# A change to a kernel

A Trainium2 kernel in raw Bass. Each change is traced through the code before it is run; then its result is given, and at the end why.

## The inputs

From the reference program:

~~~python
D_MODEL = 1024
BATCH = 1
SEQ = 512
DEPTH = 2
N_MIXERS = 2
N_POOL_GROUPS = 4
POOL_GROUP = D_MODEL // N_POOL_GROUPS
POOL_WINDOWS = (2, 4, 8, 16)
N_HEADS = 16
QK_NOPE = 64
QK_ROPE = 32
V_HEAD = 64
Q_LORA = D_MODEL // 4
KV_LORA = D_MODEL // 8
ROPE_THETA = 10000.0
D_FF = 11 * D_MODEL // 4
Q_BLOCK = 128
EPS = 1e-6
N_MOD = 9
N_POOL_LAYERS = (DEPTH + 1) // 2
N_MLA_LAYERS = DEPTH // 2
ATTN_SCALE = (QK_NOPE + QK_ROPE) ** -0.5
HEAD_DIM = 64
SB_HEADS = 8
SB_WIDTH = SB_HEADS * HEAD_DIM
NSA_HEADS = 8
NSA_KV_HEADS = 2
NSA_GROUP = NSA_HEADS // NSA_KV_HEADS
NSA_WIDTH = NSA_HEADS * HEAD_DIM
NSA_KV_WIDTH = NSA_KV_HEADS * HEAD_DIM
NSA_BRANCHES = 3
CMP_LEN = 32
CMP_STRIDE = 16
CMP_HIDDEN = 256
SEL_BLOCK = 64
SEL_TOP_N = 8
WINDOW = 512
NORM_EPS = 1e-6
FORCED_BONUS = 1e4
NEG_INF = -1e30
N_IN = 4 * SB_WIDTH + NSA_WIDTH + 6 * NSA_KV_WIDTH + NSA_BRANCHES * NSA_HEADS + NSA_WIDTH + 2 * D_MODEL
_drawn_inputs = setup_inputs
def setup_inputs(seed=0):
    out = dict(first_inputs(seed))
    for name, value in second_inputs(seed + 1).items():
        if name != "x":
            out[name + "_2"] = value
    return out
def setup_inputs(seed=0):
    import zlib
    import numpy as np
    out = dict(_drawn_inputs(seed))
    spreads = {}
    factors = {'pool_b': 3.956,
     'mla_q_norm': 6.183,
     'norm_g_2': 8.0,
     'q_norm_g_2': 8.0,
     'k_norm_g_2': 8.0,
     'cmp_pe_2': 8.0,
     'cmp_b1_2': 8.0}
    for name, (base, spread) in spreads.items():
        noise = np.random.default_rng([zlib.crc32(name.encode()), seed]).standard_normal(out[name].shape)
        drawn = base * np.exp(spread * noise) if base else spread * noise
        out[name] = __import__('jax').numpy.asarray(drawn.astype(out[name].dtype))
    for name, factor in factors.items():
        out[name] = (out[name] * factor).astype(out[name].dtype)
    return out
~~~

## The kernel

This version passes the check below. Parts that the changes do not touch are left out, as marked.

~~~python
from contextlib import ExitStack
import numpy as np
import concourse.bass as bass
from concourse import mybir
ALU = mybir.AluOpType
ACT = mybir.ActivationFunctionType
AXX = mybir.AxisListType.X
F32 = mybir.dt.float32
F32R = mybir.dt.float32r
I32 = mybir.dt.int32
P = 128
D = 1024
S = 512
# ... lines 14 to 28 left out
        self.sem, self.values, self.planned, self.given = sem, {}, 0, 0
# ... lines 30 to 37 left out
    def at(self, label):
        return self.values[label]
    def give(self, instruction, label):
        self.given += 1
        assert self.values[label] == self.given, (label, self.values[label], self.given)
        instruction.then_inc(self.sem, 1)
# ... lines 44 to 46 left out
class Chain:
    def __init__(self, engine, sem):
        self.engine, self.sem, self.n = engine, sem, 0
    def link(self, instruction):
        instruction.then_inc(self.sem, 1)
        self.n += 1
    def sync(self):
        self.engine.wait_ge(self.sem, self.n)
    def step(self, instruction):
        self.link(instruction)
        self.sync()
class Columns:
    def __init__(self):
        self.at, self.n = {}, 0
    def add(self, name, n):
        self.at[name] = self.n
# ... lines 63 to 73 left out
def kernel_program(nc, stream, ada, xT, params, consts, constsr, pool_band, mla_rope, rope_cst,
                   pos, w2, held, out, NU):
    col = param_columns()
    with ExitStack() as ctx:
        top = [(nc.sbuf_base + 63) // 64 * 64]
        def at(name, shape, dt=F32):
            size = 4 * int(np.prod(shape[1:]))
            made = nc.alloc_sbuf_tensor_at(name, shape, dt, offset=top[0])
            top[0] += (size + 31) // 32 * 32
            return made
        x_base = top[0]
        X = at("X", [P, NC, S])
        keys_hi = nc.alloc_sbuf_tensor_at("keys_hi", [P, 2, 2, S], F32R, offset=x_base)
        keys_lo = nc.alloc_sbuf_tensor_at("keys_lo", [P, 2, 2, S], F32R, offset=x_base + 16 * S)
# ... lines 88 to 92 left out
        std_base = top[0]
# ... lines 94 to 96 left out
        ta_base = top[0]
# ... lines 98 to 115 left out
        top[0] = h_base
        y_ffn = at("y_ffn", [P, NC, S])
        top[0] = h_base
        pt2_hi = at("pt2_hi", [P, 2, 4, S], F32R)
        pt2_lo = at("pt2_lo", [P, 2, 4, S], F32R)
        top[0] = region
        a_hi = at("a_hi", [P, NF, S], F32R)
        a_lo = at("a_lo", [P, NF, S], F32R)
        ada_first = nc.alloc_sbuf_tensor_at("ada_first", [P, 2 * NC, D], F32, offset=region)
        ada_raw = at("ada_raw", [P, 2, D])
        ada_acc = at("ada_acc", [P, D])
        top[0] = region
# ... lines 128 to 144 left out
        stage_loaded = sem("stage_loaded")
# ... lines 146 to 149 left out
        act_own, dve_own = sem("act_own"), sem("dve_own")
        prod = Signal(sem("products"))
# ... lines 152 to 165 left out
        part_hi = Signal(sem("part_hi"))
# ... lines 167 to 169 left out
        def bank(g):
            return psum[:, g % 4]
# ... lines 172 to 229 left out
        def plan_pool(L):
# ... lines 231 to 235 left out
            for pair in range(2):
# ... lines 237 to 256 left out
        def split_lo(dve, u, early=False):
# ... lines 258 to 260 left out
            dve.tensor_tensor(w_lo[:, u % RING], raw[:, u % RAW], w_hi[:, u % RING].bitcast(F32),
                              ALU.subtract).then_inc(lo_ready, 1)
# ... lines 263 to 266 left out
        def split_lo_loop(dve, i, per, u):
# ... lines 268 to 270 left out
            dve.tensor_tensor(w_lo[:, u % RING], raw[:, u % RAW], w_hi[:, u % RING].bitcast(F32),
                              ALU.subtract).then_inc(lo_ready, 1)
        def low_gpsimd(pool, u, i=None):
            pool.wait_ge(hi_ready, u + 1 if i is None else i * RING + (u + 1))
            pool.tensor_tensor(w_lo[:, u % RING], raw[:, u % RAW], w_hi[:, u % RING].bitcast(F32),
                               ALU.subtract).then_inc(lo_ready, 1)
# ... lines 277 to 285 left out
        def three_passes(pe, dst, weights, moving, first=True, last=True, skip=False):
            n, total = 0, 3 * len(weights)
            for wi, mi in ((0, 0), (1, 0), (0, 1)):
                for w, m in zip(weights, moving):
                    mm = pe.matmul(dst, w[wi], m[mi], start=(first and n == 0),
# ... lines 291 to 297 left out
        def chunks_of(hi, lo, ks):
            return [(hi[:, k], lo[:, k]) for k in ks]
        def free_bank(pe, g):
            pe.wait_ge(evac.sem, evac.at(("g", g - 4)))
        def dense_first(pe, L, u, g, units, lag=4):
# ... lines 303 to 346 left out
        def full_act(act, L, sources):
            for c, (src, wait) in enumerate(sources):
# ... lines 349 to 366 left out
        def pre_act(act, L, shift=None, between=None):
# ... lines 368 to 381 left out
        def low_dve(dve, L, c, shift):
            dve.wait_ge(part_hi.sem, part_hi.at((L, c)))
            if shift is None:
                op = dve.tensor_tensor(h_lo[:, c], tb[:, c % 2], h_hi[:, c].bitcast(F32), ALU.subtract)
            else:
                op = dve.scalar_tensor_tensor(out=h_lo[:, c], in0=tb[:, c % 2], scalar=mod[:, shift, c:c + 1],
                                              in1=h_hi[:, c].bitcast(F32), op0=ALU.add, op1=ALU.subtract)
            h_ready.give(op, (L, c))
        def column_dve(dve, own_order, to, gains, index, weight=1.0):
# ... lines 391 to 395 left out
        def pre_dve(dve, L, columns, shift=None):
# ... lines 397 to 402 left out
        def post_chunk_act(act, L, n, g, y, scale=1.0 / 32, bias=0.0):
# ... lines 404 to 419 left out
        def post_chunk_dve(dve, own_order, L, n, g, y):
# ... lines 421 to 437 left out
            else:
                own_order.step(product)
                added = dve.tensor_tensor(rstd[:], rstd[:], tb[:, 1], ALU.add)
                if L != "pool" and n < NC - 1:
                    own_order.link(added)
                    dve.wait_ge(sq_ready.sem, sq_ready.at(F) + 2 * n + 2)
                    own_order.link(dve.tensor_tensor(std[:], std[:], sq[:, 0], ALU.add))
# ... lines 445 to 492 left out
        def post_dve(dve, own_order, L, y, after, columns, shift, ahead):
# ... lines 494 to 508 left out
            def move(c):
                own_order.link(dve.tensor_tensor(ta[:, c % 2], y[:, c], psum[:, 6], ALU.mult))
# ... lines 511 to 639 left out
        def ffn_act(act, L, shift, segments):
# ... lines 641 to 648 left out
            def pair(i, q):
# ... lines 650 to 663 left out
            for q in range(2):
                pair(None, q)
            b = 2
            for times, j in segments:
                with act.Fori(0, times) as i:
                    for q in range(4):
                        pair(i, b + q)
# ... lines 671 to 682 left out
        def ffn_dve(dve, own_order, L, gains, mods, segments, j2):
# ... lines 684 to 691 left out
            def pair(i, q, j, rows):
# ... lines 693 to 707 left out
                f = slice(q, q + 1) if i is None else bass.ds(i * 4 + q, 1)
                dve.tensor_tensor(a_lo[:, f, :].rearrange("p a n -> p (a n)"), tb[:, s],
                                  a_hi[:, f, :].bitcast(F32).rearrange("p a n -> p (a n)"),
                                  ALU.subtract).then_inc(evac.sem, 1)
            for q in range(2):
                pair(None, q, None, ())
            b = 2
            for times, j in segments:
                with dve.Fori(0, times) as i:
                    for q in range(4):
                        pair(i, b + q, j, ADA_ROWS[q])
# ... lines 719 to 734 left out
        def pool_pe(pe, L):
            u, g = own[L, "u"], own[L, "g"]
            for group in range(4):
                pair, half = divmod(group, 2)
                s = (u + pair) % RING
                pe.wait_ge(lo_ready, u + pair + 1)
# ... lines 741 to 743 left out
                for t in range(4):
                    tok = slice(t * P, (t + 1) * P)
                    if half == 0:
                        free_bank(pe, g + 4 * pair + t)
                    mm = three_passes(pe, bank(g + 4 * pair + t)[:, 256 * half:256 * half + 256],
                                      [(h_hi[:, 2 * group + k, tok], h_lo[:, 2 * group + k, tok]) for k in range(2)],
                                      ws, first=(half == 0), last=(half == 1), skip=True)
                    if half == 1:
                        prod.give(mm, ("u", u + pair) if t == 3 else ("g", g + 4 * pair + t))
            g += 8
            pe.wait_ge(h_ready.sem, h_ready.at((L, "band")))
            for c in range(NC):
# ... lines 756 to 759 left out
                feat = slice(c * P, (c + 1) * P)
                for t in range(4):
# ... lines 762 to 769 left out
                    if t in (0, 3):
                        edge = slice(0, EDGE) if t == 0 else slice(S - EDGE, S)
# ... lines 772 to 776 left out
        def pool_act(act, L, before):
# ... lines 778 to 784 left out
            for n in range(8):
                if n == 4:
                    split_hi(act, u + 3)
                pair, t = divmod(n, 4)
                evac_split_act(act, g + n, z_hi[:, t, 512 * pair:512 * pair + 512])
# ... lines 790 to 794 left out
        def pool_dve(dve, own_order, L):
            b, scale = col.at["pool_b"], col.at["pool_scale"]
            post_columns(dve, own_order, L)
            own_order.link(dve.tensor_tensor(pool_col[:, 0], bcol[:], par[:, scale:scale + NC], ALU.mult))
# ... lines 799 to 801 left out
            edges = (slice(EDGE, 2 * EDGE), slice(P, P + EDGE))
            own_order.link(dve.tensor_tensor(band_lo[:, 0], band[:, 0, :, edges[0]],
                                             band_hi[:, 0, :, edges[0]].bitcast(F32), ALU.subtract))
            h_ready.give(dve.tensor_tensor(band_lo[:, 1], band[:, 2, :, edges[1]],
                                           band_hi[:, 2, :, edges[1]].bitcast(F32), ALU.subtract), (L, "band"))
            u, g = own[L, "u"], own[L, "g"]
            split_lo(dve, u + 2)
            for n in range(8):
                if n == 4:
                    split_lo(dve, u + 3)
                pair, t = divmod(n, 4)
                cols = slice(512 * pair, 512 * pair + 512)
# ... lines 814 to 857 left out
        def values_pe(pe, L, A, t, passes):
# ... lines 859 to 864 left out
            for n_pass in passes:
                wi, mi = ((0, 0), (1, 0), (0, 1))[n_pass]
                for j in range(n):
                    q, count = A["start"](t, j), n * n_pass + j
                    mm = pe.matmul(dst[:, q:S], A["values"](t, j)[wi],
                                   A["moving"](mi, t, P, j), start=(first and count == 0),
# ... lines 871 to 873 left out
        def softmax_act(act, L, A, extra):
            last = 4 * A["tasks"]
            def hi(k):
# ... lines 877 to 886 left out
            for k in range(last):
# ... lines 888 to 896 left out
                if k:
                    hi(k - 1)
                extra(act, "act", k, 1)
            hi(last - 1)
            extra(act, "act", last)
        def softmax_dve(dve, order, L, A, extra):
# ... lines 903 to 922 left out
            def lo(k):
# ... lines 924 to 927 left out
                turned_lo.give(dve.tensor_tensor(
                    A["place"](1, t, rows, n, i), psum[0:rows, 6 + k % 2, 0:n * P].rearrange("p (a n) -> p a n", n=P),
                    A["place"](0, t, rows, n, i).bitcast(F32), ALU.subtract), (L, k))
            extra(dve, "dve", -1)
            maximum(0)
            for k in range(last):
# ... lines 934 to 936 left out
                if k:
                    lo(k - 1)
                extra(dve, "dve", k, 1)
            lo(last - 1)
# ... lines 941 to 948 left out
        def evac_split_act(act, g, hi, factor=1.0):
            act.wait_ge(prod.sem, prod.at(("g", g)))
            evac_hi.give(act.activation(hi, bank(g), ACT.Copy, scale=factor), g)
        def evac_split_dve(dve, g, hi, lo, factor=1.0):
            dve.wait_ge(evac_hi.sem, evac_hi.at(g))
            evac.give(dve.scalar_tensor_tensor(out=lo, in0=bank(g), scalar=factor, in1=hi.bitcast(F32),
                                               op0=ALU.mult, op1=ALU.subtract), ("g", g))
        top[0] = region
# ... lines 957 to 971 left out
        top[0] = on_base
# ... lines 973 to 975 left out
        top[0] = sq_base
        kv_hi = at("kv_hi", [P, S], F32R)
        kv_lo = at("kv_lo", [P, S], F32R)
        top[0] = mla_end
# ... lines 980 to 1064 left out
        def mla_scores(pe, t, i, dst):
            q, ev = slice(i * P, (i + 1) * P), own["mla", "events"]
# ... lines 1067 to 1090 left out
        def mla_extra(L):
            def product(pe, kind, p):
# ... lines 1093 to 1100 left out
                else:
                    for j in range(4):
                        tok = slice(j * P, (j + 1) * P)
# ... lines 1104 to 1106 left out
            def heads(kind, p):
                hi, lo = (qt_hi, qt_lo) if kind == "q" else (kt_hi, kt_lo)
                return [(slice(64 * side, 64 * side + 64), (2 * p + side) % 4, hi, lo) for side in range(2)]
            def values_view(g):
                return bank(g).rearrange("p (a b n) -> p a b n", a=4, b=2)
            def high(act, kind, p):
# ... lines 1113 to 1127 left out
                else:
                    act.wait_ge(prod.sem, prod.at(("g", g)))
                    for side, (rows, slot, hi, _) in enumerate(heads(kind, p)):
                        op = act.activation(hi[rows, slot], bank(g)[rows], ACT.Copy,
                                            scale=ATTN_SCALE if kind == "q" else 1.0)
                    evac_hi.give(op, g)
            def low(dve, kind, p):
# ... lines 1135 to 1139 left out
                if kind == "v":
                    op = dve.tensor_tensor(vt_lo[:, p % 2, :, 0:3:2, :], values_view(g),
                                           vt_hi[:, p % 2, :, 0:3:2, :].bitcast(F32), ALU.subtract)
                else:
                    for rows, slot, hi, lo in heads(kind, p):
                        op = dve.scalar_tensor_tensor(out=lo[rows, slot], in0=bank(g)[rows],
                                                      scalar=ATTN_SCALE if kind == "q" else 1.0,
                                                      in1=hi[rows, slot].bitcast(F32), op0=ALU.mult,
                                                      op1=ALU.subtract)
# ... lines 1149 to 1221 left out
        def split_value_act(act, label, src, hi, factor=1.0):
            act.wait_ge(scaled.sem, scaled.at(label))
            part_hi.give(act.activation(hi, src, ACT.Copy, scale=factor), label)
        def split_value_dve(dve, label, src, hi, lo):
            dve.wait_ge(part_hi.sem, part_hi.at(label))
            h_ready.give(dve.tensor_tensor(lo, src, hi.bitcast(F32), ALU.subtract), label)
        def mla_act(act, order, L):
            u, g = own[L, "u"], own[L, "g"]
            def zeros(c):
                tile = (qt_hi, qt_lo, kt_hi, kt_lo)[c // 2]
                rows, first = ((slice(96, 128), 0), (slice(0, 32), 1))[c % 2]
# ... lines 1233 to 1252 left out
            for rows, first in ((slice(64, 96), 0), (slice(32, 64), 1)):
# ... lines 1254 to 1276 left out
        def mla_dve(dve, order, L):
# ... lines 1278 to 1299 left out
            dve.wait_ge(part_hi.sem, part_hi.at((L, "rot", "k")))
            for rows, first in ((slice(64, 96), 0), (slice(32, 64), 1)):
                op = dve.tensor_tensor(kt_lo[rows, first:4:2], tb[rows, 1:2].broadcast_to((32, 2, S)),
                                       kt_hi[rows, first:4:2].bitcast(F32), ALU.subtract)
            h_ready.give(op, (L, "rot", "k"))
            u, g = u + 4, g + 4
            for r in range(4):
                dve.wait_ge(prod.sem, prod.at(("g", g + r)))
                evac.give(dve.tensor_scalar(rotary(r), bank(g + r), ATTN_SCALE, None, ALU.mult), ("g", g + r))
            def by_cosine(r):
                dve.wait_ge(evac.sem, evac.at(("g", g + r)))
                dve.wait_ge(h_ready.sem, h_ready.at((L, "rot", r - 2 if r >= 2 else "k")))
                order.link(dve.tensor_tensor(tb[:, r % 2], rotary(r), mrope[:, 0], ALU.mult))
            def by_sine(r):
                dve.wait_ge(sums.sem, sums.at((L, "rot", r)))
                order.step(dve.tensor_tensor((std, rstd)[r % 2][:], psum[:, ROTARY_BANKS[r % 2]], mrope[:, 1],
                                             ALU.mult))
                scaled.give(dve.tensor_tensor(tb[:, r % 2], tb[:, r % 2], (std, rstd)[r % 2][:], ALU.add),
                            (L, "rot", r))
            for first in (0, 2):
                by_cosine(first)
                by_cosine(first + 1)
                by_sine(first)
                by_sine(first + 1)
                for r in (first, first + 1):
                    split_value_dve(dve, (L, "rot", r), tb[:, r % 2], qr_hi[:, r], qr_lo[:, r])
            dve.wait_ge(part_hi.sem, part_hi.at((L, "zeros")))
            softmax_dve(dve, order, L, mla_attention, mla_extra(L))
            u, g = own[L, "wo"], own[L, "wog"]
            split_lo(dve, u)
            split_lo(dve, u + 1)
            out_dve(dve, order, L, u, g, y_ffn)
            follow(dve, order, L, y_ffn)
        def out_dve(dve, order, L, u, g, y):
            post_columns(dve, order, L)
            for n in range(NC):
                split_lo(dve, u + n + LEAD)
                post_chunk_dve(dve, order, L, n, g, y)
        TAB = S + 32
        top[0] = region
        ya_hi = at("ya_hi", [P, 4, S], F32R)
        ya_lo = at("ya_lo", [P, 4, S], F32R)
# ... lines 1342 to 1357 stand in the diff
        top[0] = hybrid
        cload = at("cload", [P, NCONSTR, P])
        top[0] = hybrid
        nq_hi = at("nq_hi", [P, 4, S], F32R)
        q_lo_base = top[0]
        nq_lo = at("nq_lo", [P, 4, S], F32R)
        after_q = top[0]
        rotated_k = at("rotated_k", [P, 2, S])
        kc_hi = at("kc_hi", [P, 2, 32], F32R)
        kc_lo = at("kc_lo", [P, 2, 32], F32R)
        top[0] += 4 * (2 * S - 4 * 32)
        nv_hi = at("nv_hi", [P, 4, 2, 3, 64], F32R)
        nv_lo = at("nv_lo", [P, 4, 2, 3, 64], F32R)
        zb_base = top[0]
        zb = at("zb", [P, 4, S])
        rope_base = top[0]
        rcos = at("rcos", [P, TAB])
        rsin = at("rsin", [P, TAB])
        f_hi = at("f_hi", [P, 992], F32R)
        f_lo_base = top[0]
        f_lo = at("f_lo", [P, 992], F32R)
        hid = at("hid", [P, 2, 62])
        w2s = at("w2s", [P, 2, 256])
        kc_base = top[0]
        vc_hi = at("vc_hi", [P, 3, 64], F32R)
        vc_lo = at("vc_lo", [P, 3, 64], F32R)
        rc = at("rc", [P, 6])
        halves = at("halves", [P, 24])
        pn_base = top[0]
        pn = at("pn", [P, 2, S])
        pt_base = top[0]
        def shared(name, tile, shape, dt=F32):
            return nc.alloc_sbuf_tensor_at(name, shape, dt, offset=tile)
        rotated_q = shared("rotated_q", q_lo_base, [P, 4, S])
        f_sum = [shared("f_sum0", f_lo_base, [P, 992]), shared("f_sum1", pn_base, [P, 992])]
        f1_hi = shared("f1_hi", ta_base, [P, 992], F32R)
        f1_lo = shared("f1_lo", pn_base, [P, 992], F32R)
        inv_hi = shared("inv_hi", std_base, [P, S], F32R)
        inv_lo = shared("inv_lo", rstd_base, [P, S], F32R)
        pick = shared("pick", zb_base + 4 * S, [P, 12 * 64], F32R)
        nf = at("nf", [P, 6, S])
        zk = at("zk", [P, 2, 2, S // 2])
        top[0] = pt_base
# ... lines 1401 to 1403 left out
        ma_first = nc.alloc_sbuf_tensor_at("ma_first", [P, 4, S], F32, offset=ta_base)
        gate_b = nc.alloc_sbuf_tensor_at("gate_b", [P, NC, S], F32, offset=region)
        top[0] = rope_base
        pt1.append([at("pt1b_hi", [P, 13, P], F32R), at("pt1b_lo", [P, 13, P], F32R)])
        assert top[0] <= kc_base
        top[0] = mod_base
# ... lines 1410 to 1412 left out
        top[0] = pt_base
# ... lines 1414 to 1416 left out
        top[0] = after_q
        mg_hi = at("mg_hi", [P, NC, S], F32R)
        mg_lo_two = at("mg_lo_two", [P, 2, S], F32R)
        mg_lo_six = nc.alloc_sbuf_tensor_at("mg_lo_six", [P, 6, S], F32R, offset=rope_base)
# ... lines 1421 to 1425 left out
        weights_lo = Signal(sem("sb_weights_split"))
# ... lines 1427 to 1430 left out
        for pair in range(4):
            MERGE += [("ga", 2 * pair, 3 * pair), ("ga", 2 * pair + 1, 3 * pair + 1),
                      ("a", 2 * pair, 3 * pair + 2), ("a", 2 * pair + 1, 3 * pair + 2)]
# ... lines 1434 to 1452 left out
        def plan_hybrid(l):
# ... lines 1454 to 1463 left out
            if l == 0:
                part_hi.plan("crr")
# ... lines 1466 to 1483 left out
            for k in range(16):
                for signal in (zs, logs, softplus, exponent, weights, weights_lo):
                    signal.plan((L, k))
            for h in range(8):
                if h % 2 == 0:
                    prod.plan(("sb", L, h))
                else:
                    prod.plan(("g", cur.g))
                    prod.values["sb", L, h] = prod.planned
# ... lines 1493 to 1587 left out
                part_hi.plan((L, "mg", n))
                h_ready.plan((L, "mg", n))
            own[L, "ud"], own[L, "gd"] = cur.u, cur.g
            for n in range(NC):
                plan_unit(cur.g)
                evac.plan(("g", group()))
            own[L, "after"] = cur.g - NC
        def stream_ready(before, c):
            if isinstance(before, tuple):
                return evac.sem, evac.at(("g", own[before, "after"] + c))
            return x_ready.sem, x_ready.at((before, c))
        def natural_pe(pe, u, g, per_unit, width, units_of, between=None):
            for m in range(units_of):
                if m and between is not None:
                    between(m)
                pe.wait_ge(lo_ready, u + m + 1)
                s = (u + m) % RING
                ks = range(per_unit * m, min(per_unit * (m + 1), NC))
                for t in range(4):
                    tok = slice(t * P, (t + 1) * P)
                    if m == 0:
                        free_bank(pe, g + t)
                    mm = three_passes(
                        pe, bank(g + t)[:, 0:width], [(h_hi[:, k, tok], h_lo[:, k, tok]) for k in ks],
                        [(w_hi[:, s, (k - ks[0]) * width:(k - ks[0] + 1) * width],
                          w_lo[:, s, (k - ks[0]) * width:(k - ks[0] + 1) * width]) for k in ks],
                        first=(m == 0), last=(m == units_of - 1))
                    if m == units_of - 1 and t < 3:
                        prod.give(mm, ("g", g + t))
                prod.give(mm, ("u", u + m))
        def sb_blocks(L, m):
            h, e = divmod(m, 2)
            if e == 0:
                return [(3, slice(3 * P, S), 4 + h % 2, 0), (2, slice(2 * P, S), 4 + h % 2, P)]
            g = own[L, "sbg", 0] + h // 2 + (2 if h % 2 else 0)
            return [(1, slice(P, S), 6 + h % 2, 0), (0, slice(0, S), g % 4, 0)]
        def sb_spans(L, m):
            blocks_of = sb_blocks(L, m)
            if m % 2 == 0:
                return [(psum[:, blocks_of[0][2], 0:3 * P], slice(0, 3 * P))]
            return [(psum[:, b, 0:S - j * P], slice(SB_AT[j], SB_AT[j] + S - j * P)) for j, _, b, _ in blocks_of]
# ... lines 1629 to 1636 stand in the diff
                    return
                h = m // 2
                if m >= 4:
                    pe.wait_ge(weights.sem, weights.at((L, m - 4)))
                if m % 4 == 3 and h // 2 >= 2:
                    pe.wait_ge(evac.sem, evac.at(("g", own[L, "sbg", h // 2 - 2])))
                k_hi, k_lo = sb_keys(h // 2)
                for j, q, b, at_ in sb_blocks(L, m):
                    keys = slice(j * P, (j + 1) * P)
                    three_passes(pe, psum[:, b, at_:at_ + S - j * P],
                                 [(k_hi[:, h % 2, keys], k_lo[:, h % 2, keys])],
                                 [(ya_hi[:, h // 2, q], ya_lo[:, h // 2, q])],
                                 first=(at_ == 0), last=False, skip=True)
                    mm = pe.matmul(psum[:, b, at_:at_ + P], crr[:, R_IDENT], crr[:, R_STRICT_T], start=False,
                                   stop=True, skip_group_check=True)
                zs.give(mm, (L, m))
            def accumulate(m):
                pe.wait_ge(softplus.sem, softplus.at((L, m)))
                for j, q, b, at_ in sb_blocks(L, m):
                    for jj in range(j, 4):
                        dst = psum[:, b, at_ + (jj - j) * P:at_ + S - j * P]
                        for part in (sp_hi, sp_lo):
                            mm = pe.matmul(dst, crr[:, R_NEGTRI if jj == j else R_NEGONES],
                                           part[:, m // 2 % 2, SB_AT[jj]:SB_AT[jj] + S - jj * P],
                                           start=False, stop=True, skip_group_check=True)
                exponent.give(mm, (L, m))
            def values(h):
                g = own[L, "sbg", h // 2]
                pe.wait_ge(weights_lo.sem, weights_lo.at((L, 2 * h + 1)))
                if h % 2 == 0:
                    free_bank(pe, g)
                n = 0
# ... lines 1669 to 1675 stand in the diff
                prod.give(mm, ("sb", L, h))
            z(0)
# ... lines 1678 to 1686 stand in the diff
                if m < 16:
                    act.wait_ge(zs.sem, zs.at((L, m)))
                    if m >= 2:
                        act.wait_ge(softplus.sem, softplus.at((L, m - 2)))
                    for src, to in sb_spans(L, m):
                        order.link(act.activation(sb_t[:, to], src, ACT.Abs))
                    order.sync()
                    order.link(act.activation(sb_t[:, sb_all(m)], sb_t[:, sb_all(m)], ACT.Exp, scale=-1.0))
            def logarithms(m):
                if m < 16:
                    order.sync()
                    logs.give(act.activation(sb_t[:, sb_all(m)], sb_t[:, sb_all(m)], ACT.Ln, bias=1.0), (L, m))
            def weigh(m):
                act.wait_ge(exponent.sem, exponent.at((L, m)))
                if m >= 2:
                    act.wait_ge(weights_lo.sem, weights_lo.at((L, m - 2)))
                spans = sb_spans(L, m)
                for n, (src, to) in enumerate(spans):
                    op = act.activation(sb_w[:, to], src, ACT.Exp)
                    if n + 1 < len(spans):
                        order.link(op)
                    else:
                        weights.give(op, (L, m))
            act.preload_act_table_set("natural_log_exp_and_others")
            exps(0)
# ... lines 1712 to 1723 stand in the diff
            part_hi.give(act.activation(ya_hi[:, p], rstd[:], ACT.Copy), (L, "ya", p))
        def sb_dve(dve, order, L):
            def softpluses(m):
                dve.wait_ge(logs.sem, logs.at((L, m)))
                if m >= 4:
                    dve.wait_ge(exponent.sem, exponent.at((L, m // 2 * 2 - 3)))
                for src, to in sb_spans(L, m):
                    order.link(dve.scalar_tensor_tensor(out=sb_t[:, to], in0=src, scalar=0.0,
                                                        in1=sb_t[:, to], op0=ALU.max, op1=ALU.add))
                order.sync()
                t, hi, lo = sb_t[:, sb_all(m)], sp_hi[:, m // 2 % 2, sb_all(m)], sp_lo[:, m // 2 % 2, sb_all(m)]
# ... lines 1735 to 1746 stand in the diff
                    dve.wait_ge(prod.sem, prod.at(("g", g)))
                    if p:
                        dve.wait_ge(h_ready.sem, h_ready.at((L, "ya", p - 1)))
                    dve.wait_ge(value.sem, value.at((L, "za", p)))
                    evac.give(dve.tensor_tensor(rstd[:], bank(g), za[:, p], ALU.mult), ("g", g))
                else:
                    dve.wait_ge(part_hi.sem, part_hi.at((L, "ya", p)))
                    h_ready.give(dve.tensor_tensor(ya_lo[:, p], rstd[:], ya_hi[:, p].bitcast(F32),
# ... lines 1755 to 1767 stand in the diff
                return t // 6, t % 6 // 3, t % 3
            def run(pe, t, i, dst):
                c, side, b = parts(t)
                if t == 2 and i == 0:
                    pe.wait_ge(h_ready.sem, h_ready.at((L, "rot", 6)))
                    pe.wait_ge(evac.sem, evac.at(("g", own[L, "gb"] + G_W[1])))
                q = slice(i * P, (i + 1) * P)
                w = (i + 1) * P if b < 2 else 32
                moving = ((keys_hi[:, side, b, 0:w], keys_lo[:, side, b, 0:w]) if b < 2 else
                          (kc_hi[:, side], kc_lo[:, side]))
                three_passes(pe, dst, [(nq_hi[:, c, q], nq_lo[:, c, q])], [moving], last=False,
                             skip=True)
                if b < 2:
                    return pe.matmul(dst[:, i * P:(i + 1) * P], crr[:, R_IDENT], crr[:, R_CAUSAL],
                                     start=False, stop=True, skip_group_check=True)
                return pe.matmul(dst, crr[:, R_IDENT], crr[:, R_NEG31, 32 * i:32 * i + 32],
                                 start=False, stop=True, skip_group_check=True)
            def values(t, j):
                c, side, b = parts(t)
                pick = ((lambda v: v[:, j, b, side:side + 2, :]) if b < 2 else
                        (lambda v: v[:, side:side + 2, :]))
                pair = (nv_hi, nv_lo) if b < 2 else (vc_hi, vc_lo)
                return tuple(pick(v).rearrange("p a n -> p (a n)") for v in pair)
            def free(pe, g, t):
                if t >= 12:
                    pe.wait_ge(evac.sem, evac.at(("g", own[L, "ng", t // 6 - 2])))
            def gate(t, i):
                c, side, b = parts(t)
                g = 8 * (1, 2, 0)[b] + 4 * side + c
                return gt[:, i, g:g + 1]
            return {
                "tasks": 24, "width": lambda t, i: (i + 1) * P if t % 3 < 2 else 32, "scores": run,
                "gate": gate, "parts": {1: (0,), 2: (1,), 3: (2,)}, "p": pn, "slots": 2,
                "place": lambda m, t, rows, n, i: pt1[t % 2][m][0:rows, i:i + 3 * n - 2:3, :],
                "moving": lambda m, t, rows, j: pt1[t % 2][m][0:rows, 4 * j:3 * j + 4, :]
                .rearrange("p a n -> p (a n)"),
                "rows": lambda t: P if t % 3 < 2 else 32, "blocks": lambda t: 4 if t % 3 < 2 else 1,
                "start": lambda t, j: j * P, "values": values, "ident": ident[:],
                "group": lambda t: (own[L, "ng", t // 6], t % 6 == 0, t % 6 == 5, sparse_out(t // 6)),
                "free": free,
                "bank7": (L, "n", 6),
# ... lines 1809 to 1817 left out
        def merge_pe(pe, L, k):
            for x in range(MERGE_STEP * k, MERGE_STEP * (k + 1)):
# ... lines 1820 to 1825 left out
                (wi, mi), c = ((0, 0), (1, 0), (0, 1))[n // per], n % per
                weight = unit_blocks(u, [c if kind != "a" else 4 * (i % 2) + c])[0][wi]
                moving = ((ya_hi, ya_lo) if kind == "a" else (h_hi, h_lo))[mi][:, c]
# ... lines 1829 to 1858 left out
        def nsa_extra(L):
            def run(eng, who, k, phase=0):
# ... lines 1861 to 1887 left out
                for s in steps:
# ... lines 1889 to 1894 left out
                    else:
                        eng.wait_ge(part_hi.sem, part_hi.at((L, "yb", c)))
                        h_ready.give(eng.tensor_tensor(nq_lo[:, c], rstd[:], nq_hi[:, c].bitcast(F32),
                                                       ALU.subtract), (L, "yb", c))
# ... lines 1899 to 1927 left out
        def item_sine_dve(dve, order, L, n):
# ... lines 1929 to 1931 left out
            order.link(dve.tensor_tensor(item(n)[1], item(n)[1], tb[:, n % 2], ALU.add))
# ... lines 1933 to 1939 left out
        def inverses_dve(dve, L):
# ... lines 1941 to 1943 left out
            h_ready.give(dve.tensor_tensor(inv_lo[0:2 * ITEMS], rstd[0:2 * ITEMS],
                                           inv_hi[0:2 * ITEMS].bitcast(F32), ALU.subtract), (L, "inv"))
# ... lines 1946 to 1955 left out
        SIDES = ((slice(0, 64), 0), (slice(64, 128), 1))
        def item_hi_act(act, L, n):
# ... lines 1958 to 1961 left out
            for rows, side in SIDES:
                op = act.activation(keys_hi[rows, side, n - 4], rotated_k[rows, n - 4], ACT.Copy)
            part_hi.give(op, (L, "rot", n))
        def item_lo_dve(dve, order, L, n):
# ... lines 1966 to 1969 left out
            for rows, side in SIDES:
                op = dve.tensor_tensor(keys_lo[rows, side, n - 4], rotated_k[rows, n - 4],
                                       keys_hi[rows, side, n - 4].bitcast(F32), ALU.subtract)
            h_ready.give(op, (L, "rot", n))
        def key_zeros_dve(dve, order, l):
            dve.wait_ge(x_held, 16 * (l + 1))
            for rows, side in SIDES:
                for tile in (keys_hi, keys_lo):
                    order.link(dve.memset(tile[rows, 1 - side].bitcast(F32), 0.0))
        KEY = {"x": slice(0, 32), "turned": slice(32, 64), "scratch": slice(64, 96)}
# ... lines 1980 to 2012 left out
        def key_lo_dve(dve, L):
            dve.wait_ge(part_hi.sem, part_hi.at((L, "rot", 6)))
            for rows, side in SIDES:
                op = dve.tensor_tensor(kc_lo[rows, side], tb[rows, 1, KEY["turned"]], kc_hi[rows, side].bitcast(F32),
                                       ALU.subtract)
            h_ready.give(op, (L, "rot", 6))
        def hybrid_pe(pe, l):
# ... lines 2020 to 2031 left out
            if l == 0:
                pe.wait_ge(part_hi.sem, part_hi.at("crr"))
# ... lines 2034 to 2131 left out
        def hybrid_act(act, order, l, before):
# ... lines 2133 to 2142 left out
            if l == 0:
                for k, c in enumerate((ONES64, PERM64)):
                    act.dma_start(crf[:, k], consts[:, c * P:(c + 1) * P]).then_inc(stage_loaded, 16)
                act.dma_start(cload[:].rearrange("p a n -> p (a n)"), constsr).then_inc(stage_loaded, 16)
            if l == 0:
                act.wait_ge(stage_loaded, own[L, "loaded0"])
                part_hi.give(act.activation(crr[:], cload[:], ACT.Copy), "crr")
# ... lines 2150 to 2173 left out
            act.wait_ge(prod.sem, prod.at(("sb", L, 7)))
# ... lines 2175 to 2263 left out
            u = own[L, "ud"]
            preload(act, ACT.Sqrt)
            for n in range(NC):
                split_hi(act, u + n + LEAD)
        def tables_dve(dve, order, L):
            a, t = flat(ta, TAB), flat(pn, TAB)
            dve.wait_ge(stage_loaded, own[L, "loaded1"])
            order.step(dve.tensor_copy(a[:, 0:S], posi[:]))
            order.step(dve.tensor_reduce(t[:, 0:32], a[:, 0:S].rearrange("p (a b) -> p a b", b=16), AXX, ALU.add))
            order.link(dve.tensor_scalar(a[:, S + 31:S + 32], t[:, 31:32], 1.0 / 32, None, ALU.mult))
            order.step(dve.tensor_tensor(a[:, S:S + 31], t[:, 0:31], t[:, 1:32], ALU.add))
            order.step(dve.tensor_scalar(a[:, S:S + 31], a[:, S:S + 31], 1.0 / 32, None, ALU.mult))
            order.step(dve.tensor_scalar(a, a, rc[:, 0:1], None, ALU.mult))
            magic = 1.5 * 2 ** 23
            two_pi = 6.283185307179586
            c1 = 6.28125
            c2 = 2029.0 / 2 ** 20
            c3 = two_pi - c1 - c2
            for k in range(2):
                r = flat((tb, sq)[k], TAB)
                order.step(dve.tensor_scalar(t, a, 1 / two_pi, 0.25 * k, ALU.mult, ALU.add))
                order.step(dve.tensor_scalar(t, t, magic, None, ALU.add))
                order.step(dve.tensor_scalar(t, t, magic, None, ALU.subtract))
                order.step(dve.scalar_tensor_tensor(out=r, in0=t, scalar=-c1, in1=a, op0=ALU.mult, op1=ALU.add))
                order.step(dve.scalar_tensor_tensor(out=r, in0=t, scalar=-c2, in1=r, op0=ALU.mult, op1=ALU.add))
                order.step(dve.scalar_tensor_tensor(out=r, in0=t, scalar=-c3, in1=r, op0=ALU.mult, op1=ALU.add))
                if k:
                    order.step(dve.tensor_scalar(r, r, two_pi / 4, None, ALU.add))
                scaled.give(dve.tensor_scalar(r, r, 3.1415925, -3.1415925, ALU.min, ALU.max), (L, "angle", k))
            dve.wait_ge(value.sem, value.at((L, "trig", 1)))
            order.step(dve.tensor_scalar(rsin[:], rsin[:], rc[:, 1:2], None, ALU.mult))
        def hybrid_dve(dve, order, l):
            L = ("hy", l)
            attention = nsa_attention(l)
            ng = col.at["norm_g_2"] + 8 * l
            if l == 1:
                full_dve(dve, L)
                pre_dve(dve, L, par[:, ng:ng + 8])
            u, g = own[L, "ua"], own[L, "ga"]
            order.link(dve.memset(va_hi[:, :, :, 1, :].bitcast(F32), 0.0))
            order.step(dve.memset(va_lo[:, :, :, 1, :].bitcast(F32), 0.0))
            for c in range(8):
# ... lines 2306 to 2312 stand in the diff
                    dve.wait_ge(x_held, 16 * (l + 1))
                dve.wait_ge(evac_hi.sem, evac_hi.at(g + c))
                hi, lo = sb_keys(c - 4)
                for rows, side in SIDES:
                    op = dve.tensor_tensor(lo[rows, side], bank(g + c)[rows], hi[rows, side].bitcast(F32), ALU.subtract)
                evac.give(op, ("g", g + c))
            for m in range(4):
                split_lo(dve, u + 8 + m + LEAD)
            key_zeros_dve(dve, order, l)
            for t in range(4):
                dve.wait_ge(evac_hi.sem, evac_hi.at(g + 8 + t))
                evac.give(dve.tensor_tensor(
                    va_lo[:, t, :, 0:3:2, :], bank(g + 8 + t).rearrange("p (a b n) -> p a b n", a=4, b=2),
                    va_hi[:, t, :, 0:3:2, :].bitcast(F32), ALU.subtract), ("g", g + 8 + t))
            for c in range(4):
                split_lo(dve, u + 12 + c + LEAD)
                dve.wait_ge(prod.sem, prod.at(("g", g + 12 + c)))
                evac.give(dve.tensor_copy(za[:, c], bank(g + 12 + c)), ("g", g + 12 + c))
            sb_dve(dve, order, L)
            u, g = own[L, "ub"], own[L, "gb"]
            order.link(dve.memset(nv_hi[:, :, :, 1, :].bitcast(F32), 0.0))
            order.link(dve.memset(nv_lo[:, :, :, 1, :].bitcast(F32), 0.0))
            order.link(dve.memset(kcf[:], 0.0))
            order.link(dve.memset(vc_lo[:].bitcast(F32), 0.0))
            order.link(dve.memset(kc_hi[:].bitcast(F32), 0.0))
            order.link(dve.memset(kc_lo[:].bitcast(F32), 0.0))
            scaled.give(dve.memset(vc_hi[:].bitcast(F32), 0.0), (L, "vc"))
            order.step(dve.memset(halves[:], 0.0))
            order.link(dve.memset(halves[0:64, 10:11], 1.0))
            order.link(dve.memset(halves[64:128, 11:12], 1.0))
            c = col.at["q_norm_2"] + l
            order.link(dve.tensor_scalar(qgain[:], par[:, c:c + 1], 0.125, None, ALU.mult))
            order.sync()
            tables_dve(dve, order, L)
            for kv in range(2):
                dve.wait_ge(prod.sem, prod.at(("g", g + kv)))
                for side in range(2):
                    for odd in range(2):
                        op = dve.tensor_copy(zk[64 * odd:64 * odd + 64, kv, side],
                                             bank(g + kv)[64 * side:64 * side + 64, odd:S:2])
                        if side + odd < 2:
                            order.link(op)
                evac.give(op, ("g", g + kv))
            for kv in range(2):
                pe_col = col.at["cmp_pe"] + 32 * l + 16 * kv
                dve.wait_ge(evac.sem, evac.at(("g", g + kv)))
                for side in range(2):
                    for a in range(2):
# ... lines 2361 to 2367 left out
                        else:
                            order.link(op)
# ... lines 2370 to 2378 left out
            for t in range(4):
                dve.wait_ge(evac_hi.sem, evac_hi.at(g + G_N + t))
                order.link(dve.tensor_tensor(
                    nv_lo[:, t, :, 0:3:2, :],
                    bank(g + G_N + t)[:, 0:256].rearrange("p (a b n) -> p a b n", a=2, b=2),
                    nv_hi[:, t, :, 0:3:2, :].bitcast(F32), ALU.subtract))
# ... lines 2385 to 2401 left out
            for t in range(4):
                op = dve.tensor_scalar(gt[:, t, 0:8], gt[:, t, 0:8], rc[:, 2 + t:3 + t], None, ALU.mult)
                if t < 3:
                    order.link(op)
# ... lines 2406 to 2423 left out
            evac.give(dve.tensor_tensor(
                vc_lo[0:NCMP, 0:3:2, :], bank(g + G_W[1])[0:NCMP, 0:P].rearrange("p (a n) -> p a n", a=2),
                vc_hi[0:NCMP, 0:3:2, :].bitcast(F32), ALU.subtract), ("g", g + G_W[1]))
# ... lines 2427 to 2429 left out
            def merge_lo(n):
                dve.wait_ge(part_hi.sem, part_hi.at((L, "mg", n)))
                h_ready.give(dve.scalar_tensor_tensor(out=mg_lo(n), in0=sq[:, n % 2], scalar=0.5,
                                                      in1=mg_hi[:, n].bitcast(F32), op0=ALU.mult,
                                                      op1=ALU.subtract), (L, "mg", n))
# ... lines 2435 to 2573 left out
def hybrid_units(units, blocks, w_in, cmp_w1, w_up_a, w_up_b, w_out):
# ... lines 2575 to 2599 left out
    merge = np.concatenate([m for pair in pairs for m in pair] + [units(gate_b), units(b)])
# ... lines 2601 to 2606 left out
def constants():
# ... lines 2608 to 2627 left out
    for g, w in enumerate((2, 4, 8, 16)):
# ... lines 2629 to 2706 left out
~~~

## The check

Each version is built for the chip and then run in the instruction-level simulator with its race detector on. The run must end, and the outputs must be finite and agree with the reference within bounds. A version can fail by a data race, a semaphore race, a deadlock, NaN or inf, wrong values, a read of memory that it has not written, or a refusal by the build. The simulator fills memory that was never written with NaN and refuses most reads of bytes that still belong to an earlier tile.

## Change 1, to the kernel above

~~~diff
--- before.py
+++ after.py
@@ -1342,16 +1342,26 @@
         crr = at("crr", [P, NCONSTR, P], F32R)
         crf = at("crf", [P, 2, P])
         hybrid = top[0]
-        ka_hi = at("ka_hi", [P, 2, 2, S], F32R)
-        ka_lo = at("ka_lo", [P, 2, 2, S], F32R)
+        ka_base = top[0]
+        ka = at("ka", [P, 2, 2, 2, S], F32R)
         va_hi = at("va_hi", [P, 4, 4, 3, 64], F32R)
         va_lo = at("va_lo", [P, 4, 4, 3, 64], F32R)
         za = at("za", [P, 4, S])
         SB_AT, SB_ALL = {3: 0, 2: P, 1: 3 * P, 0: 6 * P}, 10 * P
         sp_hi = at("sp_hi", [P, 2, SB_ALL], F32R)
         sp_lo = at("sp_lo", [P, 2, SB_ALL], F32R)
-        wt_hi = at("wt_hi", [P, SB_ALL], F32R)
-        wt_lo = at("wt_lo", [P, SB_ALL], F32R)
+        WT_LAST = SB_AT[0]
+        wt_hi = [at("wt_hi0", [P, SB_ALL], F32R),
+                 nc.alloc_sbuf_tensor_at("wt_hi1", [P, SB_ALL], F32R, offset=ka_base)]
+        wt_lo0 = at("wt_lo0", [P, SB_ALL], F32R)
+        wt_lo1 = nc.alloc_sbuf_tensor_at("wt_lo1", [P, WT_LAST], F32R, offset=ka_base + 4 * SB_ALL)
+        wt_lo1_last = nc.alloc_sbuf_tensor_at("wt_lo1_last", [P, S], F32R, offset=ta_base + 4 * SB_ALL)
+        def weights_low(h, span):
+            if h % 2 == 0:
+                return wt_lo0[:, span]
+            if span.start >= WT_LAST:
+                return wt_lo1_last[:, span.start - WT_LAST:span.stop - WT_LAST]
+            return wt_lo1[:, span]
         sb_t = nc.alloc_sbuf_tensor_at("sb_t", [P, SB_ALL], F32, offset=ta_base)
         sb_w = nc.alloc_sbuf_tensor_at("sb_w", [P, SB_ALL], F32, offset=sq_base)
         assert top[0] <= nc.sbuf_usable_end, (top[0], nc.sbuf_usable_end)
@@ -1629,8 +1639,9 @@
         def sb_all(m):
             return slice(0, 3 * P) if m % 2 == 0 else slice(3 * P, SB_ALL)
         def sb_keys(pair):
-            hi, lo = (ka_hi, ka_lo) if pair < 2 else (keys_hi, keys_lo)
-            return hi[:, :, pair % 2], lo[:, :, pair % 2]
+            if pair < 2:
+                return ka[:, pair, 0], ka[:, pair, 1]
+            return keys_hi[:, :, pair % 2], keys_lo[:, :, pair % 2]
         def sb_pe(pe, L):
             def z(m):
                 if m >= 16:
@@ -1669,7 +1680,8 @@
                 for wi, mi in ((0, 0), (1, 0), (0, 1)):
                     for j in range(4):
                         v = (va_hi, va_lo)[wi][:, j, h // 2, h % 2:h % 2 + 2, :].rearrange("p a n -> p (a n)")
-                        mm = pe.matmul(bank(g)[:, j * P:S], v, (wt_hi, wt_lo)[mi][:, SB_AT[j]:SB_AT[j] + S - j * P],
+                        span = slice(SB_AT[j], SB_AT[j] + S - j * P)
+                        mm = pe.matmul(bank(g)[:, j * P:S], v, weights_low(h, span) if mi else wt_hi[h % 2][:, span],
                                        start=(n == 0 and h % 2 == 0), stop=(n == 11 and h % 2 == 1),
                                        skip_group_check=True)
                         n += 1
@@ -1678,9 +1690,9 @@
             z(1)
             for m in range(16):
                 z(m + 2)
+                accumulate(m)
                 if m % 2 == 1 and m >= 3:
                     values((m - 3) // 2)
-                accumulate(m)
             values(7)
         def sb_act(act, order, L):
             def exps(m):
@@ -1712,12 +1724,13 @@
             logarithms(0)
             for m in range(16):
                 exps(m + 1)
+                logarithms(m + 1)
                 if m:
                     weigh(m - 1)
-                logarithms(m + 1)
-                if m % 4 == 2 and m >= 6:
-                    sb_out_act(act, L, (m - 6) // 4)
+                if m % 4 == 0 and m >= 8:
+                    sb_out_act(act, L, (m - 8) // 4)
             weigh(15)
+            sb_out_act(act, L, 2)
             sb_out_act(act, L, 3)
         def sb_out_act(act, L, p):
             act.wait_ge(evac.sem, evac.at(("g", own[L, "sbg", p])))
@@ -1735,12 +1748,20 @@
                 order.step(dve.tensor_copy(hi, t))
                 softplus.give(dve.tensor_tensor(lo, t, hi.bitcast(F32), ALU.subtract), (L, m))
             def split_weights(m):
-                if m % 2 == 0 and m:
-                    dve.wait_ge(prod.sem, prod.at(("sb", L, m // 2 - 1)))
+                h = m // 2
+                if m % 2 == 0 and h >= 2:
+                    dve.wait_ge(prod.sem, prod.at(("sb", L, h - 2)))
                 dve.wait_ge(weights.sem, weights.at((L, m)))
-                w, hi, lo = sb_w[:, sb_all(m)], wt_hi[:, sb_all(m)], wt_lo[:, sb_all(m)]
-                order.step(dve.tensor_copy(hi, w))
-                weights_lo.give(dve.tensor_tensor(lo, w, hi.bitcast(F32), ALU.subtract), (L, m))
+                order.step(dve.tensor_copy(wt_hi[h % 2][:, sb_all(m)], sb_w[:, sb_all(m)]))
+                spans = [sb_all(m)]
+                if m % 4 == 3:
+                    spans = [slice(spans[0].start, WT_LAST), slice(WT_LAST, SB_ALL)]
+                for n, span in enumerate(spans):
+                    op = dve.tensor_tensor(weights_low(h, span), sb_w[:, span], wt_hi[h % 2][:, span].bitcast(F32),
+                                           ALU.subtract)
+                    if n + 1 < len(spans):
+                        order.link(op)
+                weights_lo.give(op, (L, m))
             def out(p, phase):
                 g = own[L, "sbg", p]
                 if phase == 0:
@@ -1755,13 +1776,15 @@
                                                    ALU.subtract), (L, "ya", p))
             for m in range(16):
                 softpluses(m)
-                if m:
-                    split_weights(m - 1)
-                if m % 4 in (2, 3) and m >= 6:
-                    out((m - 6) // 4, m % 4 - 2)
+                if m >= 2:
+                    split_weights(m - 2)
+                if m % 4 < 2 and m >= 8:
+                    out((m - 8) // 4, m % 4)
+            split_weights(14)
             split_weights(15)
-            out(3, 0)
-            out(3, 1)
+            for p in (2, 3):
+                out(p, 0)
+                out(p, 1)
         def nsa_attention(l):
             L = ("hy", l)
             def parts(t):
@@ -2306,7 +2329,9 @@
                 split_lo(dve, u + c + LEAD)
                 if c < 4:
                     rows, side = SIDES[c % 2]
-                    order.link(dve.memset((ka_hi, ka_lo)[c // 2][rows, 1 - side].bitcast(F32), 0.0))
+                    if l == 0 and c == 2:
+                        dve.wait_ge(part_hi.sem, part_hi.at("crr"))
+                    order.link(dve.memset(ka[rows, :, 1 - c // 2, 1 - side].bitcast(F32), 0.0))
                     evac_split_dve(dve, g + c, ya_hi[:, c], ya_lo[:, c], 0.125)
                     continue
                 if c == 6:
~~~

### Trace

**Step 1. The hunks in order.**
- Allocation: `ka_hi`/`ka_lo` become one `ka` [P, pair, hi/lo, side, S]. `wt_hi` becomes two tiles, and the low weights become `wt_lo0`, `wt_lo1` and `wt_lo1_last`, with new aliases over `ka` and after `sb_t`.
- `sb_keys`: pairs 0 and 1 are indexed out of `ka`.
- `values` in `sb_pe`: the moving operand is picked by `h % 2`.
- PE loop: `accumulate(m)` now precedes `values`.
- ACT loop: `logarithms(m + 1)` precedes `weigh(m - 1)`, and `sb_out_act` moves two trips later.
- `split_weights`: waits on head h-2, with split spans.
- DVE loop: `split_weights(m - 2)`, `out` at m >= 8, and a new tail.
- `hybrid_dve`: the zeroing is reordered, with a wait on "crr".

**Step 2. Bytes.** `ka` is 2·2·2·512·4 = 16384 bytes, the same as the two old tiles. `wt_hi0` and `wt_lo0` add 5120 each, as before, and `alloc_sbuf_tensor_at` does not move `top`. The end address is therefore unchanged. From `ka_base`, `wt_hi1` is [0, 5120) and `wt_lo1` is [5120, 5120 + 768·4 = 8192). Pair 0 of `ka` is exactly [0, 8192), so pair 1 is untouched.

**Step 3. Does `wt_lo1_last` hit something live?** It sits at `ta_base` + 5120 to 7168. `sb_t` ends at 5120, so those two are disjoint. The lines placing `tb` and `sq` are left out. However, `sb_t` already runs 1024 bytes past a 4096-byte `ta` while `sb_w` sits at `sq_base`, and `ma_first` takes 8192 bytes at `ta_base`. That fits `ta` followed by `tb`, and puts the new tile inside `tb`. In the printed attention code nothing uses `tb`. The next printed writer is `tables_dve`, on DVE after `out(3, 0)`, which waits for `prod.at(("g", g))` of pair 3. That value equals ("sb", L, 7), the last read by `values(7)`. ACT has `act.wait_ge(prod.sem, prod.at(("sb", L, 7)))`.

**Step 4. Do the spans meet?** `WT_LAST` = 768. The odd head writes 0:384 at m%4 == 2, then 384:768 and 768:1280 at m%4 == 3. PE reads j=3 at 0:128, j=2 at 128:384, j=1 at 384:768 and j=0 at 768:1280. The last goes through `span.start >= WT_LAST` to columns 0:512. No read straddles the cut. The first subtraction is linked and only the second gives `weights_lo`. Both are DVE instructions in a strict FIFO, the form `key_lo_dve` uses for its two sides.

**Step 5. Are pair 0's keys finished when `wt_hi1` is first written?** The first write is `split_weights(2)` at DVE trip 4. It follows `softpluses(4)`, which waited for logs(4), hence zs(4). PE issues `z(3)` before `z(4)`, and the Trainium skill's TensorE page states that matmuls complete in program order. The keys of h=0,1 are read only by z(0) to z(3). Pair 1 is read until z(7), outside the alias.

**Step 6. Weight buffer reuse.** `split_weights(4)`, h=2, waits for ("sb", 0) before rewriting `wt_hi0`; `split_weights(6)` waits for ("sb", 1). The last, `split_weights(14)`, waits for ("sb", 5). Odd m writes the other columns of the same head, after the even one on DVE. `weigh(m)` rewrites `sb_w` after `weights_lo` of m-2, which has the same parity and columns.

**Step 7. Can the later schedule form a cycle?** PE trip m runs z(m+2), which needs weights(m-2); accumulate(m), which needs softplus(m); then values((m-3)/2), which needs weights_lo(m-2). ACT trip m-1 gives logs(m) before weights(m-2), and needs zs(m) from PE trip m-2 and exponent(m-2). DVE trip m gives softplus(m), then weights_lo(m-2).
- First trips: softplus(0) and softplus(1) need only z(0), z(1). At trip 3, values(0) needs weights_lo(1), DVE trip 3, from weights(1), ACT trip 2, from exponent(1).
- Trip 8: the DVE wait for ("sb", 1) is met by PE trip 5.
- Last: values(6) at trip 15 needs weights_lo(13), DVE trip 15. values(7) needs weights_lo(15), from the DVE tail.

Every edge points backward or to an earlier part of the trip.

**Step 8. The delayed `out` against PE's bank waits.** z(11) is issued at PE trip 9 and waits for the evacuation of pair 0. DVE gives that at trip 8, needing values(1) from PE trip 5, split_weights(6) and softpluses(8). weights(6) comes from ACT trip 7 and exponent(6) from PE trip 6. z(15) at PE trip 13 waits for pair 1: DVE trip 12, needing values(3) from PE trip 9. In the tail, ACT runs weigh(15), then out 2, then out 3. DVE runs splits 14 and 15, then out(2, 0), out(2, 1), out(3, 0), out(3, 1). The order of `part_hi`, `h_ready` and `evac` gives stays 0, 1, 2, 3, so `Signal.give` holds its assertion.

**Step 9. PSUM banks.** Relative to sbg0, odd z uses banks 0,2,1,3,2,0,3,1 for h=0..7, and values use 0,1,2,3 per pair. values(2) on bank 1 follows weights_lo(5), which consumed z(5). values(4) on bank 2 follows weights_lo(9). values(6) on bank 3 follows weights_lo(13). z(11) on bank 0 and z(15) on bank 1 follow the evacuations of step 8. Other reuse is covered by weights(m-4). No engine reads a bank that PE is writing.

**Step 10. `sb_t`, `sp` and `ya`.** `exps(m+1)` still waits for softplus(m-1). `logarithms` still syncs after the Exp, and `weigh` touches `sb_w`, so swapping them changes no dependency. `sp` of h is rewritten at m=4 only after exponent(1), which covers all of h=0. `ya_hi[:, p]`, the queries, is overwritten after both values of the pair, hence after its last z.

**Step 11. Zeroing of `ka` against `cload`.** c=0 zeroes lo, side 1, rows 0:64: pair 0 bytes [6144, 8192) and pair 1 [14336, 16384). c=1 gives [4096, 6144) and [12288, 14336), rows 64:128. c=2 and c=3 do the same for hi from byte 0 and byte 8192. Every complementary half is covered. `NCONSTR` is left out. The old c=0 already zeroed [4096, 8192) with no crr wait and the old c=1 took [0, 4096); the new first two reach nothing in [0, 4096), and c=2 waits for "crr". ACT gives "crr" after its loads and before the `ka` evacuations, so this wait cannot close a loop. Pair 1's lo half is zeroed two trips earlier than before; the constants would have to exceed 12288 bytes to be hit there. The memset is a 64-partition pattern from 0 or 64 with later dims inside the row, which is legal.

**Step 12. Names.** Key access in `hybrid_dve` goes through `sb_keys`, which returns [P, side, S] views as before. The matching ACT line is left out; its shape contract is unchanged.

**Step 13. Weighing.** No printed line yields a fault. The riskiest access is `wt_hi1` and `wt_lo1` written over pair 0's keys, closed by the chain through `logs.at((L, 4))` ahead of `split_weights(2)`. What remains is the unseen extent of `tb` and of `cload`. The forecast is a pass.

Verdict before the run: it passes the check (chance of passing: 85 in 100).

### Result

The version passed the check. It also gave the right result on a Trainium2 chip.

## Why change 1 passed

A near version failed with a data race:

~~~text
RaceCondition: Single-core race (core 0)
WRITE(ka_111) without proper synchronization with prior op WRITE(cload_124) that updates stage_loaded to 96, but this WRITE only waited on stage_loaded >= 48. The prior op is SDMA packets on HWDGE queue of Activation (qActDynamicHW) engines 0,1,2,3,4,5,6,7,8,9,10,11,12,13,14,15 (#39 on engine 0).
Prior Instruction I-15482 : ACT DMACopy out=[dt.float32@cload_124_set:[[768, 128], [1, 768]]] in=[dt.float32@constsr_in_set:[[768, 128], [1, 768]]] queue=qActDynamicHW mode=Copy oob_is_err=True cce_op=AluOpType.bypass single_packet=False ant_dge_precooked=True  update:S[stage_loaded]+=16
[cut]
~~~

From that version to this one:

~~~diff
--- before.py
+++ after.py
@@ -1356,5 +1356,5 @@
         wt_lo0 = at("wt_lo0", [P, SB_ALL], F32R)
         wt_lo1 = nc.alloc_sbuf_tensor_at("wt_lo1", [P, WT_LAST], F32R, offset=ka_base + 4 * SB_ALL)
-        wt_lo1_last = nc.alloc_sbuf_tensor_at("wt_lo1_last", [P, S], F32R, offset=std_base)
+        wt_lo1_last = nc.alloc_sbuf_tensor_at("wt_lo1_last", [P, S], F32R, offset=ta_base + 4 * SB_ALL)
         def weights_low(h, span):
             if h % 2 == 0:
@@ -2330,5 +2330,7 @@
                 if c < 4:
                     rows, side = SIDES[c % 2]
-                    order.link(dve.memset(ka[rows, :, c // 2, 1 - side].bitcast(F32), 0.0))
+                    if l == 0 and c == 2:
+                        dve.wait_ge(part_hi.sem, part_hi.at("crr"))
+                    order.link(dve.memset(ka[rows, :, 1 - c // 2, 1 - side].bitcast(F32), 0.0))
                     evac_split_dve(dve, g + c, ya_hi[:, c], ya_lo[:, c], 0.125)
                     continue
~~~

The place most easily broken is the start of `ka`, whose bytes begin at `hybrid`, where `cload` also lies. The message gives `cload` 768 fp32 columns, so it covers bytes 0 to 3072. In `ka`, pair 0's hi half is bytes 0 to 4096 and its lo half 4096 to 8192.

The near version indexed the memset with `c // 2`. Its c=0 memset therefore zeroed pair 0, hi, side 1, bytes 2048 to 4096, on rows 0:64, while the constants' DMA could still be writing 2048 to 3072. That fits the reported `WRITE(ka_111)` against `WRITE(cload_124)`, with `stage_loaded` waited only to 48 where 96 was due. The memset is likely c=0's, as the message does not print it.

Now `1 - c // 2` sends c=0 and c=1 to the lo half, and c=2 first waits for `part_hi.at("crr")`. ACT gives that label from its copy out of `cload`, after its load wait, so both the DMA write and the read are finished. The rule, from the message and the code, is that a write to aliased bytes must wait for the earlier owner's DMA and last read.

In the older kernel, c=0 touched only bytes 4096 to 8192. Its c=1 memset of bytes 0 to 4096 came after `evac_split_dve` for c=0, whose `evac_hi` wait likely follows "crr" on ACT.

The trace in hindsight. Step 11 decided it: it placed the early memsets outside bytes 0 to 4096 and named the "crr" wait. That step left `NCONSTR` open; the message's 768 columns settle it at 3072 bytes, below both 4096 and 12288. Its claim that the wait cannot close a loop rested partly on left-out ACT lines, and the run bears it out. Step 3 inferred where `tb` lies from other aliases, and Step 12 took the left-out ACT key write on trust; the passing run supports both. Steps 5 to 8, on reuse of `ka`, the weight buffers and the delayed `out`, recount correctly. Step 13 ranked the overwrite of pair 0's keys as the riskiest access, though the near version failed at the memset that Step 11 had closed.

To carry over. When a tile that aliases a DMA staging buffer is laid out anew, recompute which bytes each early memset touches, and check that the first one to reach the staging bytes waits for the staging buffer's last reader.
